# Two-layer model step: sparse attention, state-space scan, and MLP blocks

A Trainium2 kernel in Tile, and a series of changes to it. Each change is traced through the code, then its result is given.

The kernel runs prompt and sample tokens through an attention layer and a state-space layer, each with an MLP. In the state-space part, `dt_fin` forms the cumulative decay sums of four 128-token chunks and keeps them per partition in `self.ac` and per head, as high and low parts, in `self.ac2`. For each group `ssd_bc` builds the source-by-output product `cb`, masked by `tri`; for each pair of heads `ssd_pair` broadcasts the sums by matmul, forms the decay tiles `M` on the scalar engine, multiplies them by `cb` on the vector engine, and feeds them to the `yd` matmuls. The gate then multiplies `y`, squares it for the norm and splits it for the output product. Tile derives all semaphores from the tile accesses, and the PSUM tag `s` rotates through four slots.

## The inputs

The reference program's inputs, by name, type and shape:

~~~text
x_prompt: float32 [1, 512, 1024]
x_sample: float32 [8, 1, 1024]
cache_kv_cmp: float32 [1, 40, 128, 2, 4, 64]
cache_kv_sel: float32 [1, 40, 128, 2, 4, 64]
cache_kv_win: float32 [1, 8, 512, 2, 4, 64]
state_ssm: float32 [1, 8, 32, 64, 128]
state_conv: float32 [1, 8, 3, 3072]
page_table: int32 [8, 4]
c_prompt: float32 [1, 1024]
c_sample: float32 [8, 1024]
ada_w: float32 [2, 1024, 6144]
ada_b: float32 [2, 6144]
norm_w: float32 [2, 2, 1024]
mlp_w1: float32 [2, 1024, 4096]
mlp_w2: float32 [2, 4096, 1024]
nsa_w_in: float32 [1, 1024, 2608]
nsa_w_out: float32 [1, 1024, 1024]
nsa_cmp_pe: float32 [1, 2, 32, 64]
nsa_cmp_w1: float32 [1, 2, 2048, 64]
nsa_cmp_w2: float32 [1, 2, 64, 64]
ssd_w_in: float32 [1, 1024, 5152]
ssd_conv_w: float32 [1, 4, 3072]
ssd_conv_b: float32 [1, 3072]
ssd_dt_bias: float32 [1, 32]
ssd_a_log: float32 [1, 32]
ssd_d: float32 [1, 32]
ssd_norm_w: float32 [1, 2048]
ssd_w_out: float32 [1, 2048, 1024]
final_norm_w: float32 [1024]
~~~

## The kernel

This version passes the check below. Parts that the changes do not touch are left out, as marked.

~~~python
import contextlib
import numpy as np
import concourse.bacc as bacc
import concourse.bass as bass
import concourse.tile as tile
from concourse import mybir
from concourse.bass_utils import run_bass_kernel_spmd
F32 = mybir.dt.float32
F32R = mybir.dt.float32r
I32 = mybir.dt.int32
AF = mybir.ActivationFunctionType
ALU = mybir.AluOpType
AX = mybir.AxisListType
PSUM = bass.MemoryType.PSUM
D = 1024
NB = 8
T = 520
HF = 260
NEG = -1e30
CONST_COLS = [('ident', 128), ('tri', 128), ('e2', 32), ('negq', 128), ('selb', 256),
              ('cadd', 128), ('cmul', 128), ('gsum', 128), ('gsel', 16), ('gmask', 4), ('sel2', 16), ('jc', 6)]
CONST_AT = {}
_o = 0
for _n, _w in CONST_COLS:
    CONST_AT[_n] = (_o, _w)
    _o += _w
NCONST = _o
def shape_constants():
    c = np.zeros((128, NCONST), np.float32)
    def put(name, a):
        o, w = CONST_AT[name]
        c[:a.shape[0], o:o + w] = a
    i = np.arange(128)
    put('ident', np.eye(128, dtype=np.float32))
    put('negq', np.where(i[None, :] <= i[:, None], 0.0, NEG))
    put('tri', (i[:, None] <= i[None, :]).astype(np.float32))
    t = np.arange(4)[None, :, None] * 128 + i[:, None, None]
    ok = (16 * np.arange(32)[None, None, :] + 31 <= t) & (np.arange(32) < 31)
    put('cadd', np.where(ok, 0.0, NEG).reshape(128, 128))
    put('cmul', ok.astype(np.float32).reshape(128, 128))
    j, hc = i // 32, i % 32
    gp, r, e = hc // 8, (hc // 2) % 4, hc % 2
    live = hc < 16
    g = 2 * gp + e
    b = np.arange(8)
    put('selb', np.stack([(b[:, None] == 4 * k + j[None, :]) & live[None, :] for k in range(2)], 1)
        .astype(np.float32).reshape(8, 256))
    put('gsel', ((np.arange(16)[None, :] == (g * 4 + r)[:, None]) & live[:, None]).astype(np.float32))
    put('gmask', ((np.arange(4)[None, :] == g[:, None]) & live[:, None]).astype(np.float32))
    put('gsum', ((j[:, None] == j[None, :]) & (g[:, None] == g[None, :]) & live[:, None] & live[None, :]).astype(np.float32))
    put('sel2', (((j[:, None, None] == np.arange(4)[None, None, :]) & (r[:, None, None] == np.arange(4)[None, :, None])
                  & live[:, None, None]).astype(np.float32)).reshape(128, 16))
    put('e2', (i[:, None] % 32 == np.arange(32)[None, :]).astype(np.float32))
    put('jc', np.broadcast_to(np.arange(1, 7, dtype=np.float32), (128, 6)))
    return c
def cols_of(p, s):
    return np.concatenate([p[:, :256], s[:, :4], p[:, 256:], s[:, 4:]], axis=1)
def chunks(w, kt, nc):
    n = w.shape[1] // nc
    return np.ascontiguousarray(w.reshape(kt, 128, n, nc).transpose(2, 1, 0, 3)).reshape(n, 128, kt * nc)
def head_order():
    return [(2 * gp + e) * 4 + r for gp in range(2) for r in range(4) for e in range(2)]
# ... lines 63 to 107 left out
    def by_group(v, ax):
        t = np.split(v, 24, ax)
        return np.stack([t[k] for g in range(4) for k in (16 + g, 20 + g, 4 * g, 4 * g + 1, 4 * g + 2, 4 * g + 3)], 0)
# ... lines 111 to 121 left out
OUTS = {
# ... lines 123 to 131 left out
    def uncol(a):
        a = a.reshape(a.shape[:-1] + (2, HF))
        p = np.concatenate([a[..., 0, :256], a[..., 1, :256]], -1)
        s = np.concatenate([a[..., 0, 256:], a[..., 1, 256:]], -1)
        return p, s
# ... lines 137 to 151 left out
    def ungroup(a):
        t = [None] * 24
        for g in range(4):
            for n, k in enumerate((16 + g, 20 + g, 4 * g, 4 * g + 1, 4 * g + 2, 4 * g + 3)):
                t[k] = np.moveaxis(a[:, g * 6 + n], 0, -1)
        return np.concatenate(t, -1)
# ... lines 158 to 160 left out
NW = 4
NH = 6
U1 = [128, T]
def halves(ap):
    return ap.rearrange("p (h n) -> p h n", h=2)
BOTH = slice(0, 2)
def prompt(ap, hs=BOTH):
    return halves(ap)[:, hs, 0:256]
def sample(ap, hs=BOTH):
    return halves(ap)[:, hs, 256:260]
def tok(c):
    return (c // 2) * HF + (c % 2) * 128
def ck(c):
    return slice(c * 128, (c + 1) * 128)
def run_all(gen):
    for _ in gen:
        pass
class Weaver:
    def __init__(self, gens):
        self.gens = list(gens)
        self.credit = 0.0
    def step(self, n=1.0):
        self.credit += n
        while self.credit >= 1.0 and self.gens:
            self.credit -= 1.0
            try:
                next(self.gens[0])
            except StopIteration:
                self.gens.pop(0)
                self.credit += 1.0
    def finish(self):
        while self.gens:
            run_all(self.gens.pop(0))
class Step:
    def __init__(self, nc, tc, ins, outs):
        self.nc, self.tc, self.I, self.O = nc, tc, ins, outs
        self.n = 0
        self.tags = {}
    @contextlib.contextmanager
    def phase(self, name, tags, space=None):
        kw = {} if space is None else {'space': space}
        with self.tc.tile_pool(name=name, bufs=1, **kw) as pool:
            old = {t: self.tags.get(t) for t in tags}
            for t, b in tags.items():
                if not isinstance(b, str):
                    self.tags[t] = (pool, b, t)
            for t, b in tags.items():
                if isinstance(b, str):
                    self.tags[t] = self.tags[b]
            yield pool
            self.tags.update(old)
    def nm(self, s):
        self.n += 1
        return f"{s}{self.n}"
    def tile(self, tag, shape, dt=F32):
        pool, b, tag = self.tags[tag]
        return pool.tile(list(shape), dt, name=self.nm(tag), tag=tag, bufs=b)
    def U(self, tag, dt=F32):
        return self.tile(tag, U1, dt)
    def const(self, shape, dt=F32, pool=None, name='c'):
        n = self.nm(name)
        return (pool or self.pc).tile(list(shape), dt, name=n, tag=n)
    def small(self, shape, name, bufs=4):
        return self.pc.tile(list(shape), F32, name=self.nm(name), tag=name, bufs=bufs)
    def A(self):
        return self.tile('a', [128, 2, 512])
    def C(self, name):
        o, w = CONST_AT[name]
        for first, t in self.cts:
            if first <= o < first + t.shape[1]:
                return t[:, o - first:o - first + w]
        raise KeyError(name)
    def load_consts(self, t, a, b, q=None):
        o = CONST_AT[a][0]
        e = sum(CONST_AT[b])
        (q or self.load)(t[:, 0:e - o], self.I['const'][:, o:e])
        self.cts.append((o, t[:, 0:e - o]))
    def mm(self, out, lhsT, rhs, start, stop):
        self.nc.tensor.matmul(out, lhsT, rhs, start=start, stop=stop, skip_group_check=True)
    def tr(self, out, in_):
        k = in_.shape[0]
        self.nc.tensor.transpose(out, in_, self.C('ident')[0:k, 0:k])
    def copy(self, out, in_, **kw):
        self.nc.scalar.activation(out, in_, AF.Copy, **kw)
    def act(self, out, in_, f, **kw):
        self.nc.scalar.activation(out, in_, f, **kw)
    def tt(self, out, a, b, op):
        self.nc.vector.tensor_tensor(out, a, b, op=op)
    def ts(self, out, a, s1, s2=None, op0=ALU.mult, op1=None):
        if op1 is None:
            self.nc.vector.tensor_scalar(out, a, s1, None, op0=op0)
        else:
            self.nc.vector.tensor_scalar(out, a, s1, s2, op0=op0, op1=op1)
    def stt(self, out, a, s, b, op0, op1, **kw):
        self.nc.vector.scalar_tensor_tensor(out, a, s, b, op0=op0, op1=op1, **kw)
    def vcopy(self, out, in_):
        self.nc.vector.tensor_copy(out, in_)
    def load(self, out, in_):
        self.nc.sync.dma_start(out, in_)
    def aux(self, out, in_):
        self.nc.gpsimd.dma_start(out, in_)
    def store(self, out, in_):
        self.nc.gpsimd.dma_start(out, in_)
    def load_to(self, n):
        while self.loaded < min(n, len(self.plan)):
            key = self.plan[self.loaded]
            t = self.tile('w', [128, 1024])
# ... lines 268 to 274 left out
    def source(self, key):
        I = self.I
# ... lines 277 to 286 left out
    def pages(self, t, name, b, eng):
        v = t.rearrange("p (g c) -> p g c", g=4)
        n = self.pt[0:1, b * 4:b * 4 + 4]
        if name != 'cmp':
            n = t[0:1, 0:4].bitcast(I32)
            self.nc.gpsimd.tensor_copy(n, self.pt[0:1, b * 4:b * 4 + 4])
        rs = [eng.value_load(n[:, g:g + 1], min_val=0, max_val=self.I[name].shape[0] - 1) for g in range(4)]
        for g, r in enumerate(rs):
            eng.dma_start(v[:, g, :], self.I[name][bass.ds(r, 1)].rearrange("a p c -> p (a c)"))
    def get_raw(self, key):
        assert key in self.where, key
        self.load_to(self.where[key] + NW)
        return self.raw.pop(key)
    def split(self, key):
        if key in self.hl:
            return
        r = self.get_raw(key)
        hi = self.tile('wh', [128, 1024], F32R)
        lo = self.tile('wh', [128, 1024], F32R)
        self.copy(hi, r)
        self.tt(lo, r, hi, ALU.subtract)
        self.hl[key] = (hi, lo)
    def ahead(self, key, n=2):
        k = self.order.index(key)
        for x in self.order[k:k + n + 1]:
            if x == 'stop':
                break
            if x not in self.done:
                self.split(x)
                self.done.add(x)
    def weights(self, key):
        self.ahead(key)
        return self.hl.pop(key)
# ... lines 320 to 331 left out
    def product(self, key, h):
        w = self.weights(key)
        ps = self.A()
        run_all(self.unit(ps, w, 8, 0, 128, h))
        return ps
    def first_products(self, keys, h):
        ws = [self.weights(k) for k in keys]
        ps = [self.A() for _ in keys]
        for k in range(8):
            for p, w in zip(ps, ws):
                run_all(self.unit(p, w, 8, 0, 128, h, [k]))
        return ps
    def load_ada(self, l, cg, whole=False):
        ws = []
        if whole:
            for kq in range(4):
                t = self.tile('wh', [128, 1024])
# ... lines 349 to 351 left out
        for kt in range(8):
            t = self.tile('h', [128, 512])
# ... lines 354 to 356 left out
    def ada(self, l, cg, tag='f', ws=None, fine=False):
        ps = self.tile(tag, [128, 512])
# ... lines 359 to 369 left out
        s = self.tile('ad', [128, 512])
        self.copy(s, ps)
        yield
        p = self.tile(tag, [128, 4, 4, 32])
# ... lines 374 to 382 left out
    def norm_to(self, l=None, which=0):
        self.l, self.which = l, which
        if (l, which) != (0, 0):
            self.norm_a()
        self.us = self.small([128, 8, 2, 4], 'us', 1)
        self.xa = []
    def norm_a(self):
        l, which = self.l, self.which
        o = 24 * which
        self.s = self.m[l][:, o:o + 8, :]
        self.a = self.small([128, 8, 9], 'A', 1)
        w = self.nw[:, 2 * l + which, :]
        self.stt(self.a, self.m[l][:, o + 8:o + 16, :], 1.0, w[:, :, None].to_broadcast([128, 8, 9]), ALU.add, ALU.mult)
# ... lines 396 to 412 left out
    def scaled(self, k):
        x = self.X[:, k, :]
        xa = self.U('h' if k < 7 else 'x7')
        self.copy(xa, x, scale=self.a[:, k, 0:1])
        self.tt(self.us[:, k], sample(x), halves(self.a[:, k, 1:9]), ALU.mult)
        self.xa.append(xa)
    def rnorm(self, parts, n, tags, scale=1.0, hs=(0, 1)):
        p = self.tile(tags[0], [128, 512])
# ... lines 421 to 430 left out
        b = self.tile(tags[1], [128, 512])
# ... lines 432 to 438 left out
    def norm(self, tags=('n', 'r'), fill=None):
        r = self.rnorm(self.parts, D, tags)
        next(r)
        if fill:
            next(fill)
        self.r = next(r)
    def boundary(self, tags, cg, ftag):
        ada = self.ada(1, cg, ftag, fine=True)
        for _ in range(8):
            next(ada)
        self.norm(tags, fill=ada)
        next(ada)
        h = self.modulated(lambda: next(ada))
        run_all(ada)
        return h
    def modulated(self, hook=None):
# ... lines 455 to 457 left out
        for k in range(8):
            x = self.xa[k]
            self.tt(prompt(x), prompt(x), r, ALU.mult)
            if k == 0:
                self.tt(self.us, self.us, rs[:, None].to_broadcast([128, 8, 2, 4]), ALU.mult)
                self.tt(self.us, self.us, s[:, :, 1:9].rearrange("p k (h n) -> p k h n", h=2), ALU.add)
            hi, lo = self.U('h', F32R), self.U('h', F32R)
            self.act(prompt(hi), prompt(x), AF.Identity, bias=s[:, k, 0:1])
            self.copy(sample(hi), self.us[:, k])
            self.stt(prompt(lo), prompt(x), s[:, k, 0:1], prompt(hi), ALU.add, ALU.subtract)
            self.tt(sample(lo), self.us[:, k], sample(hi), ALU.subtract)
            out.append((hi, lo))
# ... lines 470 to 473 left out
    def residual(self, l, gate, k, ps, hs=BOTH):
        g = self.m[l][:, gate * 8 + k, :]
        x = self.X[:, k, :]
        t = self.small([128, 2, 4], 't8')[:, hs]
        self.tt(t, ps[:, hs, 256:260], halves(g[:, 1:9])[:, hs], ALU.mult)
        self.tt(sample(x, hs), sample(x, hs), t, ALU.add)
        self.stt(prompt(x, hs), ps[:, hs, 0:256], g[:, 0:1], prompt(x, hs), ALU.mult, ALU.add)
    def setup(self):
        nc = self.nc
        I = self.I
        self.pt = self.const([1, 32], I32)
        self.load(self.pt, I['pt'])
        self.cts = []
        self.load_consts(self.const([128, 288]), 'ident', 'e2')
        self.cw1 = [self.U('kv') for _ in range(4)]
        for n in range(4):
            self.load(self.cw1[n][:, 0:512], I['cw1'][:, n * 512:(n + 1) * 512])
        self.cmp_raw = {}
        self.cpe = self.const([128, 2, 2, 8], pool=self.pn)
        self.aux(self.cpe.rearrange("p a b c -> p (a b c)"), I['cpe'])
        self.cw2 = self.const([64, 2, 64], pool=self.pn)
        self.aux(self.cw2.rearrange("p a b -> p (a b)"), I['cw2'])
        cin = self.tile('s', [128, 8, 32])
        self.aux(cin.rearrange("p a b -> p (a b)"), I['c'])
        self.adab = self.const([128, 2, 48])
        self.aux(self.adab, I['ada_b'])
        self.nw = self.const([128, 5, 8])
        self.aux(self.nw, I['norm_w'])
        self.X = self.const([128, 8, T])
        self.ones = self.const([128, 128])
        nc.vector.memset(self.ones, 1.0)
        self.eps = self.const([128, 1])
        nc.vector.memset(self.eps, 1e-6)
        self.identR = self.const([128, 128], F32R)
        self.vcopy(self.identR, self.C('ident'))
        self.m = [self.const([128, 48, 9]) for _ in range(2)]
        self.sc = self.const([128, 8, 32])
        th = self.tile('s', [128, 256])
        f = "p a b -> p (a b)"
        self.act(th, cin.rearrange(f), AF.Tanh, scale=0.5)
        self.stt(self.sc.rearrange(f), th, 1.0, cin.rearrange(f), ALU.add, ALU.mult)
        self.ts(self.sc.rearrange(f), self.sc.rearrange(f), 0.5)
    def setup_late(self):
        I = self.I
        wg = self.tile('s', [128, 384])
        self.aux(wg, I['w_gate'])
        self.wg = [self.tile('kv', [128, 384], F32R) for _ in range(2)]
        self.copy(self.wg[0], wg)
        self.tt(self.wg[1], wg, self.wg[0], ALU.subtract)
        t = self.tile('s', [128, 128])
        self.aux(t[:, 0:128], I['const'][:, CONST_AT['negq'][0]:CONST_AT['negq'][0] + 128])
        self.negqR = self.const([128, 128], F32R, self.pn)
        self.vcopy(self.negqR, t[:, 0:128])
        u = self.U('np')
        self.load_consts(u[:, 0:256], 'selb', 'selb', self.aux)
        self.gt = u[:, 256:448].rearrange("p (a b) -> p a b", a=4)
        self.load_consts(self.U('np'), 'cadd', 'jc', self.aux)
    def w1at(self, kv, pp, lo, hi):
        t = self.cw1[kv * 2 + pp // 4]
        return t[:, (pp % 4) * 128 + lo:(pp % 4) * 128 + hi]
    def cmp_bias(self):
        ps = self.tile('t', [64, 2])
        for kv in range(2):
            for n in range(16):
                half, pp = divmod(n, 8)
                self.mm(ps[:, kv:kv + 1], self.w1at(kv, pp, 64 * half, 64 * half + 64),
                        self.cpe[:, kv, half, pp:pp + 1], n == 0, n == 15)
        self.cb = self.const([64, 2], pool=self.pn)
        self.vcopy(self.cb, ps)
        self.w2dup = self.const([64, 2, 64], pool=self.pn)
        for n in range(2):
            self.vcopy(self.w2dup[:, n], self.cw2[:, 0])
    def cmp_hidden(self, ps, kv, n, tag):
        r = "p (a c) -> p a c"
        bs = self.tile('s', [64, 512])[:, 0:n * 32].rearrange(r, c=32)
        src = ps[:, kv, 0:n * 32].rearrange(r, c=32)
        self.act(bs, src[64:128], AF.Identity, bias=self.cb[:, kv:kv + 1])
        pre = self.tile('s', [64, 512])[:, 0:n * 32].rearrange(r, c=32)
        self.nc.gpsimd.memset(pre[:, :, 31:32], 0.0)
        self.tt(pre[:, :, 0:31], src[0:64, :, 0:31], bs[:, :, 1:32], ALU.add)
        th = self.tile(tag, [64, 512])[:, 0:n * 32]
        self.act(th, pre.rearrange("p a c -> p (a c)"), AF.Tanh, scale=0.5)
        self.stt(th, th, 1.0, pre.rearrange("p a c -> p (a c)"), ALU.add, ALU.mult)
        return th
    def load_cmp(self, b, q):
        t = self.tile('cm', [128, 2048])
        self.pages(t, 'cmp', b, q)
        self.cmp_raw[b] = t
    def cmp_sample(self):
        self.KCs = self.U('np')[:, 0:512].rearrange("p (b g c) -> p b g c", b=8, g=2)
        self.tv, th = [], []
        def keys(k):
            pk = self.tile('t', [128, 512])
            self.mm(pk, self.w2dup.rearrange("p a b -> p (a b)"), th[k], True, True)
            for e in range(2):
                src = pk[64 * e:64 * e + 64].rearrange("p (b gp e c) -> p b gp e c", b=4, gp=2, e=2)[:, :, :, e, :]
                self.act(self.KCs[64 * e:64 * e + 64, 4 * k:4 * k + 4], src, AF.Copy, scale=0.5)
        for k in range(2):
            ps = self.A()
# ... lines 573 to 587 left out
    def cmp_values(self, k):
        out = []
        for n in range(2):
            pv = self.tile('f', [32, 512])
            for q in range(8):
                c = n * 8 + q
                self.mm(pv[:, q * 64:(q + 1) * 64], self.tv[k][:, c * 32:(c + 1) * 32], self.cw2[:, 1], True, True)
            v = self.tile('s', [32, 512])
            self.act(v, pv, AF.Copy, scale=0.5)
            out += [v[:, 0:256], v[:, 256:512]]
        return out
    def gates_fin(self, ps):
# ... lines 600 to 603 left out
        p = self.tile('t', [128, 512])
# ... lines 605 to 613 left out
        p = self.tile('t', [128, 2, 3, 16])
        for k in range(2):
            self.mm(p[:, k].rearrange("p r h -> p h r"), self.C('selb')[0:8, k * 128:(k + 1) * 128], gs, True, True)
        t = self.tile('s', [128, 2, 3, 16])
# ... lines 618 to 631 left out
    def qblk_fin(self):
        for e in range(2):
            r = slice(64 * e, 64 * e + 64)
            for gp in range(2):
                o = self.qblk[r, :, gp, gp * 8 + e:gp * 8 + 8:2]
                self.vcopy(o, self.qs[r, gp * 4:gp * 4 + 4, :].rearrange("p r b -> p b r"))
    def kv_raw(self, br, n, ps):
        f = self.U('s')
        self.copy(halves(f), ps[:, :, 0:HF])
        self.store(self.O['kv'][br, n], f)
        return f
# ... lines 643 to 655 left out
    def cmp_prompt(self):
# ... lines 657 to 667 left out
        pk = self.tile('t', [128, 128])
        self.mm(pk, self.w2dup.rearrange("p a b -> p (a b)"), th, True, True)
        pv = self.tile('t', [128, 256])
# ... lines 671 to 701 left out
    def v_fin(self, br, gp, ps):
# ... lines 703 to 705 left out
        p = self.tile('t', [128, 512])
        for t in range(4):
            self.tr(p[:, t * 128:(t + 1) * 128], f[:, tok(t):tok(t) + 128])
        p2 = self.tile('f', [8, 128])
# ... lines 710 to 714 left out
    def att_cmp(self, i):
        gp = i // 4
        s = self.tile('t', [128, 512])
# ... lines 718 to 722 left out
        p = self.tile('pcm', [128, 512])
        self.copy(p, s)
        yield
        s = self.tile('t', [128, 512])
# ... lines 727 to 750 left out
        x = self.tile('t', [128, 512])
        for t in range(4):
            self.tr(x[:, ck(t)], p[:, t].rearrange("p h c -> p (h c)"))
        pt = self.tile('ptc', [128, 512])
# ... lines 755 to 758 left out
    def two(self, w):
        if w <= 256:
            t = self.U('h')
            return [t[:, 0:w], t[:, 256:256 + w]]
        return [self.U('h'), self.U('h')]
    def att_qk(self, n):
# ... lines 765 to 769 left out
        one = self.tile('sc', [128, 2, 256]) if w <= 256 else None
        self.S[n] = []
        for k in range(2):
            s = self.tile('sc', [128, 512]) if one is None else one[:, k]
# ... lines 774 to 804 left out
    def att_tr(self, n, k):
# ... lines 806 to 808 left out
        x = self.tile('t', [128, 512])
# ... lines 810 to 816 left out
    def att_pv(self, i, t):
        gp = i // 4
        pts = [self.PT.pop((i, t, e)) for e in range(2)]
        if t == 0:
            self.Ops = self.tile('o', [128, 512])
# ... lines 822 to 837 left out
    def attention(self, fill, rate):
        items = [(i, t, e) for i in range(8) for t in range(4) for e in range(2)]
        N = len(items)
# ... lines 841 to 859 left out
    def sam_cmp(self):
        s = self.tile('f', [128, 512])
# ... lines 862 to 892 left out
        q = self.tile('f', [128, 512])
# ... lines 894 to 898 left out
        pt = self.tile('ptsc', [32, 256])
# ... lines 900 to 911 left out
        for k in range(2):
            vc = self.cmp_values(k)
            yield
            o = self.tile('f', [128, 256])
# ... lines 916 to 920 left out
    def load_values(self, name, b):
        t = self.tile('wh', [128, 1024])
        if name == 'selv':
            self.pages(t, name, b, self.nc.gpsimd)
        else:
            self.load(t, self.I['winv'][b])
            self.store(self.O['kwin'][1, b], t)
        return t
    def sam_branch(self, br, k, ada):
        sel = br == 1
        s = self.tile('f', [128, 512])
# ... lines 932 to 956 left out
        p = self.tile('s', [128, 512])
# ... lines 958 to 969 left out
        x = self.tile('f', [128, 512])
        for t in range(4):
            self.tr(x[:, t * 128:(t + 1) * 128], p[:, t * 128:(t + 1) * 128])
        pt = self.tile('s', [128, 512])
        self.copy(pt, x)
        x = self.tile('f', [128, 256])
# ... lines 976 to 979 left out
        o = self.tile('f', [128, 256])
# ... lines 981 to 988 left out
    def sam_fin(self):
# ... lines 990 to 992 left out
        p = self.tile('f', [128, 512])
        for n in range(4):
            self.tr(p[:, ck(n)], self.oacc[:, ck(n)])
        o = self.tile('s', [128, 512])
# ... lines 997 to 1005 left out
    def sam_put(self):
        for i in range(8):
            hi, lo = self.oh[i]
            self.copy(sample(hi), self.osam[:, i])
            self.tt(sample(lo), self.osam[:, i], sample(hi), ALU.subtract)
    def nsa(self, h, cs):
# ... lines 1012 to 1018 left out
        self.vnew = self.tile('np', [8, 512]).rearrange("p (a b) -> p a b", a=2)
# ... lines 1020 to 1065 left out
        def hidden_fin(b, n, ps):
            sq = self.U('t')
            self.act(halves(sq), ps[:, :, 0:HF], AF.Relu)
            self.tt(sq, sq, sq, ALU.mult)
            hi, lo = self.U('hid', F32R), self.U('hid', F32R)
            self.copy(hi, sq)
            self.tt(lo, sq, hi, ALU.subtract)
            hid[b, n] = hi, lo
        def hidden(b, n):
            hidden_fin(b, n, self.product(('w1', l, b * 8 + n), h))
        def second(b, n):
            ps = self.product(('w2', l, b, n), [hid[b, k] for k in range(8)])
            self.residual(l, 5, n, ps)
            if b == 3:
                self.square(n)
                if l == 0:
                    self.scaled(n)
# ... lines 1083 to 1107 left out
    def ssd_setup(self):
        nc = self.nc
        I = self.I
# ... lines 1111 to 1118 left out
        self.aux(self.snw, I['snw'])
        self.ts(self.snw, self.snw, 0.5)
        self.dsk = self.const([128, 16], pool=pool)
        self.aux(self.dsk, I['dsk'])
        self.dtb = self.const([128, 32], pool=pool)
        self.aux(self.dtb, I['dtb'].partition_broadcast(128))
        self.abc = self.const([128, 32], pool=pool)
        self.aux(self.abc, I['alog'].partition_broadcast(128))
        self.SC = self.const([128, 24, 8, 4], pool=pool)
        for g in range(4):
            n = slice(g * 6, g * 6 + 6)
            v = self.tile('t', [128, 144])
            self.aux(v, I['cst'][:, n].rearrange("p a b c -> p (a b c)"))
            nc.gpsimd.tensor_copy(self.SC[:, n, :, 0:3].rearrange("p a b c -> p (a b) c"),
                                  v.rearrange("p (a c) -> p a c", c=3))
        self.CP = self.const([128, 24, 3], pool=pool)
        self.e2R = self.const([128, 32], F32R, pool)
        self.vcopy(self.e2R, self.C('e2'))
        self.act(self.abc, self.abc, AF.Exp)
        self.ts(self.abc, self.abc, -1.0)
        w = self.tile('t', [128, 256])
        self.aux(w, I['w_dt'])
        self.wd = [self.const([128, 256], F32R, pool) for _ in range(2)]
        self.copy(self.wd[0], w)
        self.tt(self.wd[1], w, self.wd[0], ALU.subtract)
    def dt_fin(self, ps):
        nc = self.nc
        f = self.tile('cv', [32, T])
        self.copy(halves(f), ps[0:32, :, 0:HF])
        fs = self.small([32, 2, 4], 'fs', 1)
        self.vcopy(fs, sample(f))
        p = self.tile('s', [128, 5, 32])
        for t in range(4):
            self.tr(p[:, t], f[:, tok(t):tok(t) + 128])
        self.tr(p[0:8, 4], fs.rearrange("p a b -> p (a b)"))
        def tmp():
            return self.tile('dt', [128, 5, 32])
        x = tmp()
        nc.gpsimd.memset(x, 0.0)
        self.vcopy(x[:, 0:4], p[:, 0:4])
        self.vcopy(x[0:8, 4], p[0:8, 4])
        self.tt(x, x, self.dtb[:, None, :].to_broadcast([128, 5, 32]), ALU.add)
        e = tmp()
        self.stt(e, x, -1.0, x, ALU.mult, ALU.max)
        self.act(e, e, AF.Exp, scale=-1.0)
        u = tmp()
        self.ts(u, e, 2.0, None, ALU.add)
        nc.vector.reciprocal(u, u)
        self.tt(e, e, u, ALU.mult)
        self.tt(u, e, e, ALU.mult)
        q = tmp()
        self.ts(q, u, 1.0 / 17)
        for n in (15, 13, 11, 9, 7, 5, 3):
            self.stt(q, q, 1.0 / n, u, ALU.add, ALU.mult)
        self.stt(q, q, 1.0, e, ALU.add, ALU.mult)
        self.ts(q, q, 2.0)
        dt = self.const([128, 5, 32], pool=self.ps)
        self.dt = dt
        self.stt(dt, x, 0.0, q, ALU.max, ALU.add)
        da = tmp()
        self.tt(da, dt, self.abc[:, None, :].to_broadcast([128, 5, 32]), ALU.mult)
        p = self.tile('s', [128, 512])
        d4 = da[:, 0:4].rearrange("p c h -> p (c h)")
        self.mm(p[:, 0:128], self.C('tri'), d4, True, True)
        self.mm(p[:, 128:256], self.ones, d4, True, True)
        dsm = self.small([8, 2, 32], 'dsm', 1)
        self.vcopy(dsm[:, 0], dt[0:8, 4])
        self.act(dsm[:, 1], da[0:8, 4], AF.Exp)
        for k in range(2):
            self.tr(p[0:32, 256 + 8 * k:264 + 8 * k], dsm[:, k])
        ac, ae = self.tile('dt', [128, 128]), self.tile('dt', [128, 128])
        self.copy(ac, p[:, 0:128])
        m = self.m[0].rearrange("p a b -> p (a b)")
        self.ac, self.cd, self.dtde = (m[:, ck(n)].rearrange("p (c h) -> p c h", c=4) for n in range(3))
        fl = "p c h -> p (c h)"
        self.vcopy(self.ac.rearrange(fl), p[:, 0:128])
        self.copy(ae, p[:, 128:256])
        self.act(self.cd.rearrange(fl), p[:, 128:256], AF.Exp)
        self.tt(ae, ae, ac, ALU.subtract)
        self.act(ae, ae, AF.Exp)
        self.tt(self.dtde.rearrange(fl), ae, dt[:, 0:4].rearrange(fl), ALU.mult)
        sdt = self.small([32, 16], 'sdt', 1)
        self.vcopy(sdt, p[0:32, 256:272])
        p = self.tile('s', [128, 512])
        for c in range(4):
            self.tr(p[0:32, c * 128:(c + 1) * 128], ac[:, c * 32:(c + 1) * 32])
        self.ac2 = self.const([128, 512], F32R, self.ps)
        self.copy(self.ac2[0:32], p[0:32, :])
        self.tt(self.ac2[32:64], p[0:32, :], self.ac2[0:32], ALU.subtract)
        self.vcopy(self.ac2[64:128], self.ac2[0:64])
        p = self.tile('s', [128, 512])
        e2 = self.C('e2')
        for q in range(16):
            for e in range(2):
                self.mm(p[64 * e:64 * e + 64, q * 16:q * 16 + 16],
                        e2[0:32, 2 * q + e:2 * q + e + 1].to_broadcast([32, 64]), sdt, True, True)
        self.sdb = self.const([128, 16, 2, 8], pool=self.ps)
        self.copy(self.sdb.rearrange("p a b c -> p (a b c)"), p[:, 0:256])
    def conv(self, n, ps, xs, tag):
        nc = self.nc
        r = self.U('cv')
        nc.gpsimd.memset(r[:, 0:3], 0.0)
        self.copy(r[:, 3:515].rearrange("p (h n) -> p h n", h=2), ps[:, :, 0:256])
        self.vcopy(self.SC[:, n, :, 3].rearrange("p (h n) -> p h n", h=2), ps[:, :, 256:260])
        nc.gpsimd.tensor_copy(self.CP[:, n, :], r[:, 512:515])
        y = self.tile(tag, [128, 512])
        w = self.cvw[:, n, :]
        b = self.cvb[:, n:n + 1]
        self.act(y, r[:, 3:515], AF.Identity, scale=w[:, 3:4], bias=b)
        for k in range(3):
            self.stt(y, r[:, k:k + 512], w[:, k:k + 1], y, ALU.mult, ALU.add)
        th = self.tile('th', [128, 512])
        self.act(th, y, AF.Tanh)
        self.pool_stt(y, th, 1.0, y, ALU.add, ALU.mult)
        t = self.small([128, 8, 4], 'cvs', 2)
        self.tt(t, self.SC[:, n], w[:, None, :].to_broadcast([128, 8, 4]), ALU.mult)
        self.nc.vector.tensor_reduce(xs, t, AX.X, ALU.add)
        self.ts(xs, xs, b, None, ALU.add)
        t = self.small([128, 8], 'cvt', 2)
        self.act(t, xs, AF.Tanh)
        self.stt(xs, t, 1.0, xs, ALU.add, ALU.mult)
        return y
    def pool_stt(self, out, a, s, b, op0, op1):
        self.nc.vector.scalar_tensor_tensor(out, a, s, b, op0=op0, op1=op1)
    def ssd_bc(self, g, first):
        G = {}
        xs = self.small([128, 6, 8], 'xs', 2)
        ps = first.pop() if first else self.product(('w_ssd', 10 * g), self.h)
        B = self.conv(6 * g, ps, xs[:, 0], 'g')
        C = self.conv(6 * g + 1, self.product(('w_ssd', 10 * g + 1), self.h), xs[:, 1], 'g')
        p = self.tile('s', [128, 512])
        for c in range(4):
            self.mm(p[:, ck(c)], B[:, ck(c)], C[:, ck(c)], True, True)
        cb = self.tile('g', [128, 512])
        self.tt(cb.rearrange("p (c l) -> p c l", c=4), p.rearrange("p (c l) -> p c l", c=4),
                self.C('tri')[:, None, :].to_broadcast([128, 4, 128]), ALU.mult)
        p = self.tile('s', [128, 512])
        for c in range(4):
            self.tr(p[:, ck(c)], B[:, ck(c)])
        bt = self.tile('g', [128, 512])
        self.copy(bt, p)
        p = self.tile('s', [8, 2, 128])
        for n in range(2):
            self.tr(p[:, n], xs[:, n])
        r = self.tile('th', [8, 2, 128])
        self.vcopy(r, p)
        bc = self.tile('bc', [128, 2, 8, 128])
        d = self.pd.tile([2, 8, 128], F32, name=self.nm('dr'), tag='dr', bufs=2)
        self.load(d.rearrange("a b c -> b a c"), r)
        self.load(bc.rearrange("p a b c -> p (a b c)"), d.rearrange("a b c -> (a b c)").partition_broadcast(128))
        bc = [bc[:, n] for n in range(2)]
        return dict(C=C, cb=cb, bt=bt, xs=xs, bc=bc)
    def ssd_x(self, g, t, G):
        n = 10 * g + 2 + 2 * t
        return self.conv(6 * g + 2 + t, self.product(('w_ssd', n), self.h), G['xs'][:, 2 + t], 'x')
    def ssd_state(self, q):
        w = self.tile('ss', [128, 8, 128])
        self.load(w.rearrange("p b n -> p (b n)"), self.I['ssm'][q])
        return w
    def ssd_pair(self, g, t, X, G, w):
        q = 4 * g + t
        C, cb, bt, xs, bc = (G[k] for k in ('C', 'cb', 'bt', 'xs', 'bc'))
        M = []
        ps = [self.tile('s', [128, 512]) for _ in range(2)]
        for e in range(2):
            r = slice(64 * e, 64 * e + 64)
            self.mm(ps[e], self.e2R[r, 2 * q + e:2 * q + e + 1].to_broadcast([64, 128]), self.ac2[r], True, True)
        for e in range(2):
            h = 2 * q + e
            p = ps[e]
            m = self.tile('M', [128, 512])
            for c in range(4):
                self.act(m[:, ck(c)], p[:, ck(c)], AF.Relu, scale=-1.0, bias=self.ac[:, c, h:h + 1])
            self.act(m, m, AF.Exp, scale=-1.0)
            self.tt(m, m, cb, ALU.mult)
            M.append(m)
        E = self.tile('E', [128, 512])
        for e in range(2):
            r = slice(64 * e, 64 * e + 64)
            self.act(E[r, 128:512], ps[e][r, 128:512], AF.Exp)
        p = self.tile('s', [128, 512])
        for c in range(4):
            self.tr(p[:, ck(c)], X[:, ck(c)])
        pv = p.rearrange("p (c h d) -> p c h d", c=4, h=2)
        h = slice(2 * q, 2 * q + 2)
        xd = []
        for f in (self.dtde[:, :, h], self.dt[:, 0:4, h]):
            o = self.tile('xd', [128, 512])
            ov = o.rearrange("p (c h d) -> p c h d", c=4, h=2)
            if not xd:
                self.tt(ov, pv, f[:, :, :, None].to_broadcast([128, 4, 2, 64]), ALU.mult)
            else:
                for c in range(4):
                    for e in range(2):
                        self.copy(ov[:, c, e], pv[:, c, e], scale=f[:, c, e:e + 1])
            xd.append(o)
        xde, xdt = xd
        p = self.tile('s', [128, 512])
        for c in range(4):
            self.mm(p[:, ck(c)], bt[:, ck(c)], xde[:, ck(c)], True, True)
        st = self.tile('st', [128, 512])
        self.copy(st[:, 0:128], p[:, 0:128])
        for c in range(1, 4):
            for e in range(2):
                a = slice(c * 128 + 64 * e, c * 128 + 64 * e + 64)
                b = slice(c * 128 - 128 + 64 * e, c * 128 - 64 + 64 * e)
                self.stt(st[:, a], st[:, b], self.cd[:, c, 2 * q + e:2 * q + e + 1], p[:, a], ALU.mult, ALU.add)
        self.store(self.O['ssm_p'][q], st[:, 384:512])
        yd = self.tile('s', [128, 512])
        for c in range(4):
            for e in range(2):
                self.mm(yd[64 * e:64 * e + 64, ck(c)], xdt[:, c * 128 + 64 * e:c * 128 + 64 * e + 64],
                        M[e][:, ck(c)], True, True)
        yo = self.tile('s', [128, 512])
        for c in range(1, 4):
            self.mm(yo[:, ck(c)], st[:, ck(c - 1)], C[:, ck(c)], True, True)
        y = self.U('y')
        self.stt(prompt(y), X.rearrange("p (h n) -> p h n", h=2), self.dsk[:, q:q + 1],
                 yd.rearrange("p (h n) -> p h n", h=2), ALU.mult, ALU.add)
        self.tt(E[:, 128:512], E[:, 128:512], yo[:, 128:512], ALU.mult)
# ... lines 1339 to 1343 left out
        for b in range(8):
            v = w[:, b]
            x = self.tile('xb', [128, 128])
            self.act(x, bc[0][:, b], AF.Copy, scale=x8[:, b:b + 1])
            self.pool_stt(v, v, self.sdb[:, q, 1, b:b + 1], x, ALU.mult, ALU.add)
            self.stt(x, v, 1.0, bc[1][:, b], ALU.mult, ALU.mult, accum_out=ys[:, b:b + 1])
        self.store(self.O['ssm_s'][q], w.rearrange("p b n -> p (b n)"))
        self.stt(sample(y), halves(xs[:, 2 + t]), self.dsk[:, q:q + 1], halves(ys), ALU.mult, ALU.add)
        return y
    def ssd_gate(self, g, t, y):
# ... lines 1354 to 1356 left out
        v = ps[:, :, 0:HF]
        self.act(halves(z), v, AF.Tanh, scale=0.5)
        self.stt(halves(z), halves(z), 1.0, v, ALU.add, ALU.mult)
        self.tt(y, y, z, ALU.mult)
        if q == 0:
            self.yss = self.U('yss')
            self.act(self.yss, y, AF.Square)
        else:
            self.act(z, y, AF.Square)
            if q < 15:
                self.nc.gpsimd.tensor_tensor(self.yss, self.yss, z, op=ALU.add)
            else:
                self.ysq = z
        hi, lo = self.U('yh', F32R), self.U('yh', F32R)
        w = self.snw[:, q:q + 1]
        self.act(hi, y, AF.Copy, scale=w)
# ... lines 1373 to 1388 left out
    def out_add(self, n, ps):
        a = halves(self.acc[n])
        self.tt(a, a, ps[:, :, 0:HF], ALU.add)
# ... lines 1392 to 1402 left out
    def ssd(self, h):
        self.h = h
        self.yh, self.acc = {}, {}
        G = {}
# ... lines 1407 to 1413 left out
        X = {}
# ... lines 1415 to 1462 left out
        def product(n, h, ks):
            run_all(self.unit(ps[n], w[n], 8, 0, 128, hid, ks, (h,)))
# ... lines 1465 to 1481 left out
    def final(self, h, r, rs):
        X = self.X
# ... lines 1484 to 1494 left out
    def make_plan(self):
        E = []
        def ada(l, *cgs):
            for cg in cgs:
                E.extend(('ada', l, cg, k) for k in range(4))
        def w(*key):
            E.append(key)
# ... lines 1502 to 1551 left out
        seen = set()
        def put(k):
            if k not in seen:
                seen.add(k)
                self.plan.append(k)
# ... lines 1557 to 1569 left out
    def start(self):
        self.setup()
        with self.phase('start', {'cm': 3}):
            for b, q in enumerate((self.nc.sync, self.nc.scalar, self.nc.gpsimd)):
                self.load_cmp(b, q)
            self.load_x()
# ... lines 1576 to 1578 left out
            def seq(b):
                next(cs)
                if b + 3 < 8:
                    self.load_cmp(b + 3, self.nc.sync)
            def ada(cg):
                run_all(self.ada(0, cg, ws=ws.pop(cg)))
# ... lines 1585 to 1590 left out
            seq(2)
            ws[0] = self.load_ada(0, 0, True)
            self.norm_to(0, 0)
            self.norm(('t', 'o'))
# ... lines 1595 to 1612 left out
    def load_x(self):
        for n in range(2):
            v = slice(4 * n, 4 * n + 4)
            self.load(self.X[:, v].rearrange("p k t -> p (k t)"), self.I['x'][:, v].rearrange("p k t -> p (k t)"))
    def products_phase(self, name):
        return self.phase(name, {'a': 2}, PSUM)
    def build(self, stop=None):
# ... lines 1620 to 1629 left out
                with self.phase('scp', {'sc': 4}, PSUM):
                    self.attend()
                with self.products_phase('ap2'):
                    self.nsa_out()
                    if stop == 'nsa':
                        return
                    h = self.boundary(('t', 'o'), BOUND_CGS[0], 'f')
        with self.tc.tile_pool(name='e', bufs=1) as self.pe:
            with self.phase('m', {'hid': 32, 't': 3, 'ad': 1, 'sq': 2, 'ssq': 1, 'x7': 't'}), \
                    self.phase('mp', {**base, 'f': 2}, PSUM), self.products_phase('ap3'):
                self.mlp(0, h, MLP_CGS, self.ssd_setup)
                if stop == 'mlp':
                    return
                h = self.boundary(('n', 'r'), BOUND_CGS[1], 'f')
            with self.phase('s', {'g': 5, 'cv': 2, 'x': 2, 'th': 2, 'xd': 3, 'st': 2, 'M': 2, 'E': 1, 'y': 1, 'z': 1,
                                  'acc': 8, 'bc': 1, 'ss': 2, 'xb': 3, 'yss': 1, 'yh': 8,
                                  'sq': 'M', 'x7': 'M', 'ssq': 'st', 'ad': 'xd', 'dt': 'acc'}) as self.ps, \
                    self.phase('sp', {'s': 4}, PSUM), self.products_phase('ap4'), \
                    self.tc.tile_pool(name='dr', bufs=2, space=bass.MemoryType.DRAM) as self.pd:
                self.ssd(h)
                if stop == 'ssd':
                    return
                h = self.boundary(('s', 's'), BOUND_CGS[2], 's')
        with self.phase('m1', {'hid': 32, 't': 3, 'sq': 2, 'ssq': 1, 'x7': 't'}), \
                self.phase('mp1', {'n': 2, 'r': 2}, PSUM), self.products_phase('ap5'):
            self.mlp(1, h, {})
MLP_CGS = {(0, 2): 3, (0, 6): 5, (1, 2): 6, (2, 2): 8, (2, 6): 9, (3, 3): 11}
SSD_CGS = {}
def ssd_seq():
    out = [('bc', 0), ('x', 0)]
    for q in range(16):
        g, t = divmod(q, 4)
        nxt = [('x', q + 1)] if q < 15 else []
        if t == 3:
            out += [('pair', q)] + ([('bc', g + 1)] if g < 3 else []) + nxt
        else:
            out += nxt + [('pair', q)]
# ... lines 1667 to 1672 left out
SSD_SEQ = ssd_seq()
SAM_ORDER = ((2, 0), (2, 1), (1, 0), (1, 1))
ATT_RATE = 1.2
TR, PV = 2, 5
BOUND_CGS = (2, 4, 10)
OUT_CG = 7
def program(nc, tc, ins, outs, stop=None):
    s = Step(nc, tc, ins, outs)
    with tc.tile_pool(name="c", bufs=1) as s.pc, s.phase('w', {'w': NW, 'wh': NH, 'h': 16}):
        s.build(stop)
        if stop:
            for k in range(8):
                s.load(outs['y'][k], s.X[:, k, :])
def kernel(**inputs):
    x = {k: np.asarray(v) for k, v in inputs.items()}
    arrays = host_inputs(x)
    nc = bacc.Bacc("TRN2", target_bir_lowering=False, num_devices=1)
    ins = {k: nc.dram_tensor(f"in_{k}_dram", v.shape, mybir.dt.from_np(v.dtype), kind="ExternalInput").ap()
           for k, v in arrays.items()}
    outs = {k: nc.dram_tensor(f"out_{k}_dram", s, F32, kind="ExternalOutput").ap() for k, s in OUTS.items()}
# ... lines 1693 to 1697 left out
~~~

## The check

Each version is built for the chip and then run in the instruction-level simulator with its race detector on. The run must end, and the outputs must be finite and agree with the reference within bounds. A version can fail by a data race (a PSUM bank conflict among them), a semaphore race, a deadlock, NaN or inf, wrong values, a read of memory that it has not written, or a refusal by the build. The simulator fills memory that was never written with NaN and refuses most reads of bytes that still belong to an earlier tile. Tile gives a tile its slot at its first write; tiles of one tag take their slots in the order in which the code first writes them, while other ready work may be reordered; a deadlock over slots is found when the kernel is built.

## Change 1, to the kernel above

~~~diff
--- before.py
+++ after.py
@@ -1250,8 +1250,7 @@
         for c in range(4):
             self.mm(p[:, ck(c)], B[:, ck(c)], C[:, ck(c)], True, True)
         cb = self.tile('g', [128, 512])
-        self.tt(cb.rearrange("p (c l) -> p c l", c=4), p.rearrange("p (c l) -> p c l", c=4),
-                self.C('tri')[:, None, :].to_broadcast([128, 4, 128]), ALU.mult)
+        self.copy(cb, p)
         p = self.tile('s', [128, 512])
         for c in range(4):
             self.tr(p[:, ck(c)], B[:, ck(c)])
~~~

The change fills `cb` in `ssd_bc` with a plain scalar-engine copy of the product in `p`, in place of the vector multiply by the `tri` constant. Two things are to be checked: whether each `M` tile is zero wherever the source position is later than the output position when the `yd` matmuls read it, and whether the copy into `cb` finishes reading `p` before its `s` slot is reused.

`ssd_pair` computes `AF.Relu` of `self.ac` at source s minus the sum at output l, then `Exp` with `scale=-1.0`. For s later than l the source's sum is the lower one, the difference is negative, `Relu` gives 0 and `Exp` gives 1. The multiply by `cb` is the step that has to remove these entries, and the copied `cb` holds the plain product of `B` and `C` at every s and l. `M` there equals that product, not zero.

`self.copy(cb, p)` is an accessor of its `s` tile, and Tile's release of the tile depends on every accessor. The transposes of `B` write another `s` tile, and a write that reuses the first slot waits for the copy. That place holds.

The `yd` matmuls sum over all 128 source rows of a chunk. Output position 0 receives 127 later tokens, each with decay weight one, and only position 127 receives none. `yd` enters `y` directly, so the prompt output depends on future tokens and its values are wrong.

Verdict: it gives wrong values.

Result: the version gave wrong values.

~~~text
output 0 (1, 512, 1024): relative error 6.636e-01 (under 2e-2 is asked for); farthest at (0, 48, 154): 4.5925750732421875 for -4.500712871551514
output 1 (8, 1, 1024): relative error 3.008e-06 (under 2e-2 is asked for); farthest at (2, 0, 162): -7.4288835525512695 for -7.42893123626709
output 2 (1, 1, 512, 2, 4, 64): relative error 2.162e-06 (under 2e-2 is asked for); farthest at (0, 0, 321, 1, 0, 63): -3.728954792022705 for -3.728982448577881
output 3 (1, 8, 1, 2, 4, 64): relative error 2.843e-06 (under 2e-2 is asked for); farthest at (0, 5, 0, 1, 1, 1): -3.119610548019409 for -3.1196274757385254
output 4 (1, 1, 512, 2, 4, 64): relative error 2.153e-06 (under 2e-2 is asked for); farthest at (0, 0, 388, 0, 1, 41): 5.264166831970215 for 5.264194011688232
[cut]
~~~

## Change 2, to the kernel above

~~~diff
--- before.py
+++ after.py
@@ -17,7 +17,7 @@
 T = 520
 HF = 260
 NEG = -1e30
-CONST_COLS = [('ident', 128), ('tri', 128), ('e2', 32), ('negq', 128), ('selb', 256),
+CONST_COLS = [('ident', 128), ('tri', 128), ('e2', 32), ('negq', 128), ('negs', 128), ('selb', 256),
               ('cadd', 128), ('cmul', 128), ('gsum', 128), ('gsel', 16), ('gmask', 4), ('sel2', 16), ('jc', 6)]
 CONST_AT = {}
 _o = 0
@@ -34,6 +34,7 @@
     put('ident', np.eye(128, dtype=np.float32))
     put('negq', np.where(i[None, :] <= i[:, None], 0.0, NEG))
     put('tri', (i[:, None] <= i[None, :]).astype(np.float32))
+    put('negs', np.where(i[:, None] <= i[None, :], 0.0, NEG))
     t = np.arange(4)[None, :, None] * 128 + i[:, None, None]
     ok = (16 * np.arange(32)[None, None, :] + 31 <= t) & (np.arange(32) < 31)
     put('cadd', np.where(ok, 0.0, NEG).reshape(128, 128))
@@ -520,10 +521,13 @@
         self.wg = [self.tile('kv', [128, 384], F32R) for _ in range(2)]
         self.copy(self.wg[0], wg)
         self.tt(self.wg[1], wg, self.wg[0], ALU.subtract)
-        t = self.tile('s', [128, 128])
+        t = self.tile('s', [128, 256])
         self.aux(t[:, 0:128], I['const'][:, CONST_AT['negq'][0]:CONST_AT['negq'][0] + 128])
+        self.aux(t[:, 128:256], I['const'][:, CONST_AT['negs'][0]:CONST_AT['negs'][0] + 128])
         self.negqR = self.const([128, 128], F32R, self.pn)
         self.vcopy(self.negqR, t[:, 0:128])
+        self.negsR = self.const([128, 128], F32R)
+        self.vcopy(self.negsR, t[:, 128:256])
         u = self.U('np')
         self.load_consts(u[:, 0:256], 'selb', 'selb', self.aux)
         self.gt = u[:, 256:448].rearrange("p (a b) -> p a b", a=4)
@@ -1189,9 +1193,9 @@
         ac, ae = self.tile('dt', [128, 128]), self.tile('dt', [128, 128])
         self.copy(ac, p[:, 0:128])
         m = self.m[0].rearrange("p a b -> p (a b)")
-        self.ac, self.cd, self.dtde = (m[:, ck(n)].rearrange("p (c h) -> p c h", c=4) for n in range(3))
+        self.nac, self.cd, self.dtde = (m[:, ck(n)].rearrange("p (c h) -> p c h", c=4) for n in range(3))
         fl = "p c h -> p (c h)"
-        self.vcopy(self.ac.rearrange(fl), p[:, 0:128])
+        self.ts(self.nac.rearrange(fl), p[:, 0:128], -1.0)
         self.copy(ae, p[:, 128:256])
         self.act(self.cd.rearrange(fl), p[:, 128:256], AF.Exp)
         self.tt(ae, ae, ac, ALU.subtract)
@@ -1250,8 +1254,7 @@
         for c in range(4):
             self.mm(p[:, ck(c)], B[:, ck(c)], C[:, ck(c)], True, True)
         cb = self.tile('g', [128, 512])
-        self.tt(cb.rearrange("p (c l) -> p c l", c=4), p.rearrange("p (c l) -> p c l", c=4),
-                self.C('tri')[:, None, :].to_broadcast([128, 4, 128]), ALU.mult)
+        self.copy(cb, p)
         p = self.tile('s', [128, 512])
         for c in range(4):
             self.tr(p[:, ck(c)], B[:, ck(c)])
@@ -1288,14 +1291,15 @@
             p = ps[e]
             m = self.tile('M', [128, 512])
             for c in range(4):
-                self.act(m[:, ck(c)], p[:, ck(c)], AF.Relu, scale=-1.0, bias=self.ac[:, c, h:h + 1])
-            self.act(m, m, AF.Exp, scale=-1.0)
+                self.act(m[:, ck(c)], p[:, ck(c)], AF.Exp, bias=self.nac[:, c, h:h + 1])
             self.tt(m, m, cb, ALU.mult)
             M.append(m)
+        sp = self.tile('sp', [64, 2, 64], F32R)
+        self.nc.gpsimd.tensor_copy(sp, self.e2R[0:64, 2 * q:2 * q + 2, None].to_broadcast([64, 2, 64]))
+        p = self.tile('s', [128, 512])
+        self.mm(p[:, 128:512], sp.rearrange("p a b -> p (a b)"), self.ac2[0:64, 128:512], True, True)
         E = self.tile('E', [128, 512])
-        for e in range(2):
-            r = slice(64 * e, 64 * e + 64)
-            self.act(E[r, 128:512], ps[e][r, 128:512], AF.Exp)
+        self.act(E[:, 128:512], p[:, 128:512], AF.Exp)
         p = self.tile('s', [128, 512])
         for c in range(4):
             self.tr(p[:, ck(c)], X[:, ck(c)])
@@ -1642,7 +1646,7 @@
                     return
                 h = self.boundary(('n', 'r'), BOUND_CGS[1], 'f')
             with self.phase('s', {'g': 5, 'cv': 2, 'x': 2, 'th': 2, 'xd': 3, 'st': 2, 'M': 2, 'E': 1, 'y': 1, 'z': 1,
-                                  'acc': 8, 'bc': 1, 'ss': 2, 'xb': 3, 'yss': 1, 'yh': 8,
+                                  'acc': 8, 'bc': 1, 'ss': 2, 'xb': 3, 'yss': 1, 'yh': 8, 'sp': 1,
                                   'sq': 'M', 'x7': 'M', 'ssq': 'st', 'ad': 'xd', 'dt': 'acc'}) as self.ps, \
                     self.phase('sp', {'s': 4}, PSUM), self.products_phase('ap4'), \
                     self.tc.tile_pool(name='dr', bufs=2, space=bass.MemoryType.DRAM) as self.pd:
~~~

The change adds a `negs` constant and `negsR`, computes `M` with one `Exp` biased by `self.nac`, copies `cb` without `tri`, and builds `E` from a separate matmul through `sp`. Two things are to be checked: whether `M` is finite and zero for source positions later than the output position, and whether the `sp` matmul gives each half of `E` its own head's cumulative sums.

`ps[e]` receives one matmul, from `e2R` and `ac2`, so each row s holds the sum at l. `negsR` is filled in `setup_late`, but no matmul in `ssd_pair` adds it. `Exp` with the `self.nac` bias gives exp of the sum at l minus the sum at s, which exceeds 1 for s later than l, and `self.copy(cb, p)` leaves those entries of `cb` nonzero. `M` is therefore large there, not zero.

`sp` holds column `2 * q` of `e2R` in its first 64 columns and `2 * q + 1` in the other 64. Each column selects the high and low rows of its head in `ac2[0:64]`. Both halves of `E` are right.

The `yd` matmuls sum the large entries into `y`, most of them at early positions of a chunk. At `dt` 0.693 and rate one, 127 steps give exp(88.0), still finite in fp32. A square overflows once its input passes 1.8e19, or exp(44.4). `ssd_gate` applies `AF.Square` to the whole of `y`, and its result there is inf.

Verdict: it produces NaN or inf.

Result: the version produced NaN or inf.

~~~text
NonfiniteError: dt.float32@y1912_12814_set:[[520, 128], [1, 520]]_acted has 10305 nonfinite elements, 15.482271634615385%
~~~

## Change 3, to the kernel above

~~~diff
--- before.py
+++ after.py
@@ -17,7 +17,7 @@
 T = 520
 HF = 260
 NEG = -1e30
-CONST_COLS = [('ident', 128), ('tri', 128), ('e2', 32), ('negq', 128), ('selb', 256),
+CONST_COLS = [('ident', 128), ('tri', 128), ('e2', 32), ('negq', 128), ('negs', 128), ('selb', 256),
               ('cadd', 128), ('cmul', 128), ('gsum', 128), ('gsel', 16), ('gmask', 4), ('sel2', 16), ('jc', 6)]
 CONST_AT = {}
 _o = 0
@@ -34,6 +34,7 @@
     put('ident', np.eye(128, dtype=np.float32))
     put('negq', np.where(i[None, :] <= i[:, None], 0.0, NEG))
     put('tri', (i[:, None] <= i[None, :]).astype(np.float32))
+    put('negs', np.where(i[:, None] <= i[None, :], 0.0, NEG))
     t = np.arange(4)[None, :, None] * 128 + i[:, None, None]
     ok = (16 * np.arange(32)[None, None, :] + 31 <= t) & (np.arange(32) < 31)
     put('cadd', np.where(ok, 0.0, NEG).reshape(128, 128))
@@ -520,10 +521,13 @@
         self.wg = [self.tile('kv', [128, 384], F32R) for _ in range(2)]
         self.copy(self.wg[0], wg)
         self.tt(self.wg[1], wg, self.wg[0], ALU.subtract)
-        t = self.tile('s', [128, 128])
+        t = self.tile('s', [128, 256])
         self.aux(t[:, 0:128], I['const'][:, CONST_AT['negq'][0]:CONST_AT['negq'][0] + 128])
+        self.aux(t[:, 128:256], I['const'][:, CONST_AT['negs'][0]:CONST_AT['negs'][0] + 128])
         self.negqR = self.const([128, 128], F32R, self.pn)
         self.vcopy(self.negqR, t[:, 0:128])
+        self.negsR = self.const([128, 128], F32R)
+        self.vcopy(self.negsR, t[:, 128:256])
         u = self.U('np')
         self.load_consts(u[:, 0:256], 'selb', 'selb', self.aux)
         self.gt = u[:, 256:448].rearrange("p (a b) -> p a b", a=4)
@@ -1189,9 +1193,9 @@
         ac, ae = self.tile('dt', [128, 128]), self.tile('dt', [128, 128])
         self.copy(ac, p[:, 0:128])
         m = self.m[0].rearrange("p a b -> p (a b)")
-        self.ac, self.cd, self.dtde = (m[:, ck(n)].rearrange("p (c h) -> p c h", c=4) for n in range(3))
+        self.nac, self.cd, self.dtde = (m[:, ck(n)].rearrange("p (c h) -> p c h", c=4) for n in range(3))
         fl = "p c h -> p (c h)"
-        self.vcopy(self.ac.rearrange(fl), p[:, 0:128])
+        self.ts(self.nac.rearrange(fl), p[:, 0:128], -1.0)
         self.copy(ae, p[:, 128:256])
         self.act(self.cd.rearrange(fl), p[:, 128:256], AF.Exp)
         self.tt(ae, ae, ac, ALU.subtract)
@@ -1250,8 +1254,7 @@
         for c in range(4):
             self.mm(p[:, ck(c)], B[:, ck(c)], C[:, ck(c)], True, True)
         cb = self.tile('g', [128, 512])
-        self.tt(cb.rearrange("p (c l) -> p c l", c=4), p.rearrange("p (c l) -> p c l", c=4),
-                self.C('tri')[:, None, :].to_broadcast([128, 4, 128]), ALU.mult)
+        self.copy(cb, p)
         p = self.tile('s', [128, 512])
         for c in range(4):
             self.tr(p[:, ck(c)], B[:, ck(c)])
@@ -1282,20 +1285,24 @@
         ps = [self.tile('s', [128, 512]) for _ in range(2)]
         for e in range(2):
             r = slice(64 * e, 64 * e + 64)
-            self.mm(ps[e], self.e2R[r, 2 * q + e:2 * q + e + 1].to_broadcast([64, 128]), self.ac2[r], True, True)
+            self.mm(ps[e], self.e2R[r, 2 * q + e:2 * q + e + 1].to_broadcast([64, 128]), self.ac2[r], True, False)
+        for e in range(2):
+            self.mm(ps[e].rearrange("p (c l) -> p c l", c=4), self.identR,
+                    self.negsR[:, None, :].to_broadcast([128, 4, 128]), False, True)
         for e in range(2):
             h = 2 * q + e
             p = ps[e]
             m = self.tile('M', [128, 512])
             for c in range(4):
-                self.act(m[:, ck(c)], p[:, ck(c)], AF.Relu, scale=-1.0, bias=self.ac[:, c, h:h + 1])
-            self.act(m, m, AF.Exp, scale=-1.0)
+                self.act(m[:, ck(c)], p[:, ck(c)], AF.Exp, bias=self.nac[:, c, h:h + 1])
             self.tt(m, m, cb, ALU.mult)
             M.append(m)
+        sp = self.tile('sp', [64, 2, 64], F32R)
+        self.nc.gpsimd.tensor_copy(sp, self.e2R[0:64, 2 * q:2 * q + 2, None].to_broadcast([64, 2, 64]))
+        p = self.tile('s', [128, 512])
+        self.mm(p[:, 128:512], sp.rearrange("p a b -> p (a b)"), self.ac2[0:64, 128:512], True, True)
         E = self.tile('E', [128, 512])
-        for e in range(2):
-            r = slice(64 * e, 64 * e + 64)
-            self.act(E[r, 128:512], ps[e][r, 128:512], AF.Exp)
+        self.act(E[:, 128:512], p[:, 128:512], AF.Exp)
         p = self.tile('s', [128, 512])
         for c in range(4):
             self.tr(p[:, ck(c)], X[:, ck(c)])
@@ -1642,7 +1649,7 @@
                     return
                 h = self.boundary(('n', 'r'), BOUND_CGS[1], 'f')
             with self.phase('s', {'g': 5, 'cv': 2, 'x': 2, 'th': 2, 'xd': 3, 'st': 2, 'M': 2, 'E': 1, 'y': 1, 'z': 1,
-                                  'acc': 8, 'bc': 1, 'ss': 2, 'xb': 3, 'yss': 1, 'yh': 8,
+                                  'acc': 8, 'bc': 1, 'ss': 2, 'xb': 3, 'yss': 1, 'yh': 8, 'sp': 1,
                                   'sq': 'M', 'x7': 'M', 'ssq': 'st', 'ad': 'xd', 'dt': 'acc'}) as self.ps, \
                     self.phase('sp', {'s': 4}, PSUM), self.products_phase('ap4'), \
                     self.tc.tile_pool(name='dr', bufs=2, space=bass.MemoryType.DRAM) as self.pd:
~~~

The change accumulates `negsR` through `identR` onto `ps[e]`, computes `M` with one `Exp` biased by `self.nac`, copies `cb` without `tri`, and builds `E` from a separate `sp` matmul. Two things are to be checked: whether the accumulated `NEG` entries fall exactly where the source position is later than the output position, and whether the added `s` tile can get a slot among the four in `ssd_pair`.

`negs` is 0 where the row is at most the column and `NEG` elsewhere. `identR` as stationary operand passes row s of `negsR` to output row s, repeated for four chunks, so `ps[e]` gains -1e30 exactly where s is later than l. The first matmul starts the group over all 512 columns, one bank; the second has start `False`. The Trainium skill's PSUM page states that such a matmul adds where the bits are set. The two `ps` tiles lie in separate banks. `Exp` then gives 0 for later sources and at most about 1 otherwise, and 0 times a finite `cb` is 0. `E` reads the unmasked `sp` product, whose two column halves select heads `2 * q` and `2 * q + 1`.

In the lines printed, `ssd_pair` writes seven `s` tiles: two `ps`, the `sp` product, the transposes of `X`, the states, `yd` and `yo`. The fifth, sixth and seventh wait until earlier ones are released. The first three are read by the `M` and `E` activations, the fourth by the `xd` products and the fifth by the `st` updates; none of these needs a later `s` tile of the pair, so no circle forms.

Verdict: it passes the check.

Result: the version passed the check.
